# A change to a kernel

A Trainium2 kernel in raw Bass. Each change is traced through the code before it is run; then its result is given, and at the end why.

## The inputs

From the reference program:

~~~python
D_MODEL = 1024
BATCH = 1
SEQ = 256
DEPTH = 2
PLE_DIM = 256
D_FF = 2816
D_RNN = D_MODEL
RNN_BLOCKS = 16
RNN_BW = D_RNN // RNN_BLOCKS
CONV_W = 4
RG_C = 8.0
N_HEADS = 8
HEAD_DIM = 128
D_ATTN = N_HEADS * HEAD_DIM
Q_BLOCK = 128
N_IN = 2 * D_RNN + 3 * D_ATTN + N_HEADS + 2 * D_MODEL
EPS = 1e-6
GRID_W = 64
CTX_LEN = 256
CONV_WIDTH = 31
CONV_PAD = (CONV_WIDTH - 1) // 2
N_Q_HEADS = 16
N_KV_HEADS = 4
HEAD_DIM_2 = 64
WINDOW = 128
BLOCK = 128
ROPE_BASE = 10000.0
NORM_EPS = 1e-6
N_MOD = 9
N_CONV_LAYERS = (DEPTH + 1) // 2
N_ATTN_LAYERS = DEPTH // 2
Q_DIM = N_Q_HEADS * HEAD_DIM_2
KV_DIM = N_KV_HEADS * HEAD_DIM_2
_drawn_inputs = setup_inputs
def setup_inputs(seed=0):
    out = dict(first_inputs(seed))
    for name, value in second_inputs(seed + 1).items():
        if name != "x":
            out[name + "_2"] = value
    return out
def setup_inputs(seed=0):
    import zlib
    import numpy as np
    out = dict(_drawn_inputs(seed))
    spreads = {}
    factors = {'merge_b': 8.0,
     'rg_ba': 24.613,
     'rg_bx': 8.0,
     'q_norm': 5.802,
     'k_norm': 6.455,
     'ple_norm': 4.62,
     'ple_b_gate': 8.0,
     'conv_pw1_b_2': 8.0,
     'conv_dw_b_2': 5.441,
     'conv_ln_g_2': 2.688,
     'conv_ln_b_2': 7.131,
     'conv_pw2_b_2': 4.57,
     'attn_sink_2': 8.0}
    for name, (base, spread) in spreads.items():
        noise = np.random.default_rng([zlib.crc32(name.encode()), seed]).standard_normal(out[name].shape)
        drawn = base * np.exp(spread * noise) if base else spread * noise
        out[name] = __import__('jax').numpy.asarray(drawn.astype(out[name].dtype))
    for name, factor in factors.items():
        out[name] = (out[name] * factor).astype(out[name].dtype)
    return out
~~~

## The kernel

This version passes the check below. Parts that the changes do not touch are left out, as marked.

~~~python
import numpy as np
import concourse.bass as bass
from concourse import mybir
F32 = mybir.dt.float32
F32R = mybir.dt.float32r
ALU = mybir.AluOpType
ACT = mybir.ActivationFunctionType
AX_X = mybir.AxisListType.X
P = 128
T = 256
D = 1024
C = D // P
DEPTH = 2
F = 2816
FC = F // P
# ... lines 16 to 19 left out
N_MOD = 9
# ... lines 21 to 33 left out
FFN_UNITS = 34
K_MIX, K_FFN2, K_PLE, K_LAYER = FFN_UNITS, FFN_UNITS + 40, 2 * FFN_UNITS + 40, 2 * FFN_UNITS + 48
K_SECOND = DEPTH * K_LAYER
K2_CONV, K2_PW2 = K_SECOND + FFN_UNITS, K_SECOND + FFN_UNITS + 8
K2_FFN2 = K2_PW2 + 4
K2_L1 = K2_FFN2 + FFN_UNITS
K2_KV = K2_L1 + FFN_UNITS
K2_Q, K2_WO, K2_FFN4 = K2_KV + 2, K2_KV + 6, K2_KV + 10
# ... lines 42 to 80 left out
class Unit:
    def __init__(self, k):
        self.k = k
        self.par = k % 2
        self.raw = RAW_OF_UNIT.get(k, 0)
        self.slot = self.raw % 4
    def later(self, by):
        return Unit(self.k + by)
    def last(self):
        return self.k >= K2_END
    def depth(self):
        if self.k < K_SECOND and self.k % K_LAYER >= K_PLE:
            return C if (self.k % K_LAYER - K_PLE) % 2 == 0 else PLE // P
        for first in FFN_STARTS:
            if first + FFN_UNITS - 4 <= self.k < first + FFN_UNITS:
                return GROUPS[2]
        return C
    def raw_full(self):
        return 16 * (self.raw // 4 + 1)
    def split_free(self, t):
        return 2 * self.k + t + 5
    def hi_done(self, t):
        return 2 * self.k + t + 1
    def lo_done(self, t):
        return 2 * self.k + t + 9
    def mm_done(self, t):
        return 2 * self.k + t + 9
    def banks_free(self):
        return self.k // 2 + 1
    def read_out(self):
        return self.k // 2 + 2
# ... lines 112 to 121 left out
    return norm in SUMMED_ON_PE
def summed_in_first_block(norm):
    return norm in SUMMED_IN_FIRST_BLOCK
# ... lines 125 to 148 left out
    tok = np.arange(T)
# ... lines 150 to 162 left out
def build(nc, A, out):
    off = [(nc.sbuf_base + 31) // 32 * 32]
    def sb(name, shape, dt=F32, at=None):
        size = 4 * int(np.prod(shape[1:]))
        where = off[0] if at is None else at
        if at is None:
            off[0] += (size + 31) // 32 * 32
        return nc.alloc_sbuf_tensor_at(name, shape, dt, offset=where)
    from contextlib import ExitStack
    ctx = ExitStack()
# ... lines 173 to 182 stand in the diff
        fl_at = off[0]
        Fl = sb("Fl", [P, 2, C, T], F32R)
# ... lines 185 to 196 left out
        wh = sb("wh", [P, 2, C, 256], F32R)
        wl = sb("wl", [P, 2, C, 256], F32R)
        Gb = sb("Gb", [P, C, T])
# ... lines 200 to 205 left out
        Tt = sb("Tt", [P, 2, 512])
        tt_r = sb("tt_r", [P, 2, 512], F32R, at=tt_at)
        Pp = sb("Pp", [P, 2, 512])
        ss_at = off[0]
        Ss = sb("Ss", [P, 512])
        rr_at = off[0]
        Rr = sb("Rr", [P, 512])
        par = sb("par", [P, PAR_TILES, P])
# ... lines 214 to 221 left out
        MOD = sb("MOD", [P, DEPTH, N_MOD * C, 2])
        tiny = sb("tiny", [P, 64])
        gain0 = sb("gain0", [P, C])
# ... lines 225 to 230 stand in the diff
        assert off[0] <= nc.sbuf_usable_end, (off[0], nc.sbuf_usable_end)
# ... lines 232 to 235 left out
        conv_sq = Gb[:].rearrange("p c t -> p (c t)")[:, 0:4 * T].rearrange("p (n f) -> p n f", f=2 * T)
# ... lines 237 to 239 left out
        kraw = Gb[:].rearrange("p c t -> p (c t)")[:, 0:1024].rearrange("p (n t) -> p n t", n=2)
# ... lines 241 to 243 left out
        v2 = Vb[:].rearrange("p n d -> p (n d)")[:, 0:4 * 256].rearrange("p (n d) -> p n d", n=4)
# ... lines 245 to 250 stand in the diff
        scores = Tt[:, 0, 0:384]
        probsT = Tt[:, 1, 0:384]
        ps = ctx.enter_context(nc.psum_tensor("ps", [P, 8, 512], F32))
        def sem(name):
            return ctx.enter_context(nc.semaphore(name))
        raw_full, first_quarters = [sem(f"raw_full{i}") for i in range(4)], [sem(f"first_quarter{i}") for i in range(2)]
        hi_done, lo_done, mm_done = sem("hi_done"), sem("lo_done"), sem("mm_done")
        first_hi, first_lo = sem("first_hi"), sem("first_lo")
        banks_free = [sem(f"banks_free{i}") for i in range(2)]
# ... lines 260 to 267 left out
        rs_done, rb_done = sem("rs_done"), sem("rb_done")
        sq_done, ss_done, std_done, hp_done, hh_done, h_done = (
# ... lines 270 to 274 left out
        tanh_done, fh_done, f_done = sem("tanh_done"), sem("fh_done"), sem("f_done")
# ... lines 276 to 292 left out
        u_written = sem("u_written")
        shifted_in = [sem(f"shifted_in{i}") for i in range(2)]
        shifted_in_act = [sem(f"shifted_in_act{i}") for i in range(2)]
        last_in, last_in_act = sem("last_in"), sem("last_in_act")
        cv_done, mu_mm, cen_done, csq_done, var_mm, mean_there, var_there, mb_done, cstd_done, z_done, zp_done, zh_done, z_there = (
            sem(n) for n in ("cv_done", "mu_mm", "cen_done", "csq_done", "var_mm", "mean_there", "var_there", "mb_done", "cstd_done",
                             "z_done", "zp_done", "zh_done", "z_there"))
        rot_mm, rot_done, dup_mm, dup_done = (sem(n) for n in ("rot_mm", "rot_done", "dup_mm", "dup_done"))
        r2_done = sem("r2_done")
# ... lines 302 to 307 stand in the diff
        def pair(u):
            return ps[:, 2 * u.par:2 * u.par + 2, 0:T]
        def two(ap):
            return ap.rearrange("p (s n) -> p s n", s=2)
# ... lines 312 to 315 left out
        def shifted_row(slot, r):
# ... lines 317 to 322 stand in the diff
            return 0 if j == C - 1 else 4 + j % 2
        def parts_before(hn):
            return 2 * C * (min(hn, 7) - DEPTH)
        def number(norm):
            return norm + 2 if isinstance(norm, int) and norm > 10 else norm + 1
# ... lines 328 to 501 left out
        def _(pe):
# ... lines 503 to 505 left out
            def keep_busy(b, n, of=ident):
                for _ in range(n):
                    nc.tensor.matmul(ps[:, b, 0:P], of, of, start=True, stop=True)
# ... lines 509 to 516 left out
            def value_products(u, kc):
                for t in range(4):
                    tok = slice((t % 2) * P, (t % 2) * P + P)
                    o = ps[:, 2 * u.par + t // 2, (t % 2) * T:(t % 2 + 1) * T]
                    nc.tensor.matmul(o, Hh[:, t // 2, kc, tok], wh[:, u.par, kc, :], start=(kc == 0 and t % 2 == 0), stop=False,
                                     skip_group_check=True)
                    nc.tensor.matmul(o, Hl[:, t // 2, kc, tok], wh[:, u.par, kc, :], start=False, stop=False,
                                     skip_group_check=True)
                    mm = nc.tensor.matmul(o, Hh[:, t // 2, kc, tok], wl[:, u.par, kc, :], start=False, stop=(kc == C - 1),
                                          skip_group_check=True)
                if kc == C - 1:
                    mm.then_inc(mm_done, 2)
# ... lines 529 to 538 left out
            def two_units(u, xh, xl, n, ready, behind, after_first=None, second=None, low_ready=None):
                v = u.later(1)
                def chunk(w, kc):
                    for t in range(2):
                        mm = three_products(w, xh, xl, n, kc, t)
                        if kc == C - 1:
                            mm.then_inc(mm_done, 1)
                pe.wait_ge(lo_done, u.lo_done(1))
                pe.wait_ge(banks_free[u.par], u.banks_free())
                for kc in range(C + behind):
                    if kc < C:
                        ready(kc)
                        if low_ready is not None:
                            high_then_low(u, xh, xl, n, kc, low_ready)
                        else:
                            chunk(u, kc)
                    if kc == C - 1 and after_first is not None:
                        after_first()
                    if kc == behind:
                        pe.wait_ge(lo_done, v.lo_done(1))
                        pe.wait_ge(banks_free[v.par], v.banks_free())
                    if kc >= behind:
                        (second or chunk)(v, kc - behind)
            def linear(u, xh, xl, n, kc_n=C, ready=None, tiles=(0, 1), together=True, between={}, quarters=False):
                def products(kc, t):
                    return three_products(u, xh, xl, n, kc, t, kc_n)
                if ready is not None and len(tiles) == 2 and together:
                    pe.wait_ge(lo_done, u.lo_done(1))
                    pe.wait_ge(banks_free[u.par], u.banks_free())
                    for kc in range(kc_n):
                        if kc in between:
                            between[kc]()
                        ready(kc)
                        for t in tiles:
                            mm = products(kc, t)
                            if kc == kc_n - 1:
                                mm.then_inc(mm_done, 1)
                    return
                for t in tiles:
                    if t > 0 or not quarters:
                        pe.wait_ge(lo_done, u.lo_done(t))
                    if t == 0:
                        pe.wait_ge(banks_free[u.par], u.banks_free())
                    for kc in range(kc_n):
                        if t * C + kc in between:
                            between[t * C + kc]()
                        if quarters and t == 0 and kc % (C // 2) == 0:
                            pe.wait_ge(first_lo, kc // (C // 2) + 1)
                        if ready is not None and t == 0:
# ... lines 588 to 593 stand in the diff
                return lambda kc: buf[:, 0:2, kc, :]
            def h_ready(norm):
                return lambda kc: pe.wait_ge(h_done, norm * C + (kc + 1))
# ... lines 597 to 601 left out
            def sums(norm, last, n):
                if not last:
                    pe.wait_ge(sqa_done, 2 * (norm - 4 * DEPTH - 2) + 2)
                for t in range(2):
                    if last and t == 0:
                        pe.wait_ge(sqh_done, norm - 4 * DEPTH - 1)
                    elif last:
                        pe.wait_ge(sq_done, norm * 4)
                    mm = sum_rows(4, squares_of(3 if last else 0, n)[:, :, t], n, not last and t == 0, last and t == 1)
                if last:
                    mm.then_inc(ss_done, 1)
# ... lines 613 to 634 left out
            def spread_roots(b, count, n):
                pe.wait_ge(rs_done, count)
                for g in range(4):
                    one_row = ident[:, 32 * g:32 * g + 1].to_broadcast([P, P])
# ... lines 639 to 652 stand in the diff
                def last_sum():
                    if summed_in_first_block(norm):
# ... lines 655 to 660 left out
                def spread_norm():
                    if norm == 0:
                        pe.wait_ge(co_in, 16)
                    spread_roots(4, number(norm), T)
                return {sums_at + (1 if norm in (2, 6) else 0): last_sum, spread_at: spread_norm}
            def ffn(k, fi, hn, n, after, norm=None):
# ... lines 667 to 673 stand in the diff
                            uh, ul = unscaled(norm)
                            first = g == 0 and i == 0
                            if first and norm == 0:
                                linear(u, part(uh, n, 1), part(ul, n, 1), n, ready=u_ready(norm), together=False,
                                       quarters=True)
                            elif norm == 0 and g == 0 and i == 1:
                                linear(u, part(uh, n, 1), part(ul, n, 1), n, between=norm_between(0, 1, 7))
                            else:
                                between = {}
                                if norm == 4 and g == 0 and i < 2:
                                    sums_or_spread = norm_between(4, 6, 2)
                                    between = {6: sums_or_spread[6]} if first else {2: sums_or_spread[2]}
                                elif first:
                                    between = norm_between(norm)
# ... lines 688 to 690 left out
                        else:
                            done = fi * FC + g * 8
                            def ready(kc, done=done):
# ... lines 694 to 702 left out
                if deferred(after):
                    return
                if after == 15:
                    sums(after, False, n)
                    keep_busy(6, 5)
# ... lines 708 to 715 stand in the diff
                ffn(l * K_LAYER, l * 2, None, T, l * 4 + 1, norm=l * 4)
                k = l * K_LAYER + K_MIX
                uh, ul = unscaled(l * 4 + 1)
                for m in range(3):
                    linear(Unit(k + m), part(uh, T, 1), part(ul, T, 1), T, ready=u_ready(l * 4 + 1) if m == 0 else None,
                           between=norm_between(l * 4 + 1) if m == 0 else {})
# ... lines 722 to 892 left out
            def moments(j):
                pe.wait_ge(cen_done if j < 2 else cv_done, j + 1)
                sum_rows(6, QK[:, :, j, :], 512, j == 0, j == C - 1)
# ... lines 896 to 902 stand in the diff
                    depthwise(j - 1)
# ... lines 904 to 906 left out
            keep_busy(5, 12)
# ... lines 908 to 918 left out
            spread_roots(7, 12, 512)
# ... lines 920 to 923 left out
            keep_busy(1, 16)
# ... lines 925 to 931 stand in the diff
            def rotate(i, src):
                ue = Unit(K2_KV if i == 0 else K2_Q + i - 1)
                pe.wait_ge(banks_free[ue.par], ue.read_out())
                if i >= 2:
                    pe.wait_ge(rot_done, i - 1)
                nc.tensor.matmul(two(ps[:, rot_bank(i), :]), ro[:, RO_ROT:RO_ROT + P], src, start=True, stop=True) \
# ... lines 938 to 944 stand in the diff
                    rotate(j, q_tiles(j - 1))
                def two_keys(j=j):
                    if j == 1:
                        pe.wait_ge(rot_done, 1)
                    for kv in range(2 * j - 2, 2 * j):
                        if kv >= 2:
                            pe.wait_ge(dup_done, kv - 1)
                        nc.tensor.matmul(ps[:, 6 + kv % 2, :], ro[:, RO_DUP + P * (kv % 2):RO_DUP + P * (kv % 2 + 1)],
                                         kraw[:, kv // 2, :], start=True, stop=True).then_inc(dup_mm, 1)
                if j < 3:
                    linear(Unit(K2_Q + j), part(Hh, T), part(Hl, T), T,
                           between={0: (), 1: {2: two_keys, 2 * C - 1: rotate_last},
# ... lines 957 to 1017 left out
                head_values2(STEPS - 1)
# ... lines 1019 to 1025 stand in the diff
            def hi(u, t):
                if u.last():
# ... lines 1028 to 1030 left out
                act.wait_ge(mm_done, u.split_free(t))
# ... lines 1032 to 1043 left out
            def squares(norm_i, i, n, u=None):
                if i == 3:
                    root_table()
                if u is not None:
                    act.wait_ge(banks_free[u.par], u.read_out())
                on_pe = summed_on_pe(norm_i)
                if i >= 2 and on_pe:
                    act.wait_ge(sqm_done, squares_summed_on_pe(norm_i, i - 1))
                elif i >= 2 and summed_in_first_block(norm_i):
                    act.wait_ge(sqb_done, squares_summed(norm_i, i - 1))
                elif i >= 2:
                    act.wait_ge(sqa_done, 2 * (norm_i - 4 * DEPTH - 2) + (i - 1))
                dst = squares_of(i, n, on_pe)
# ... lines 1057 to 1062 stand in the diff
                for t in range(2):
                    if t == 0:
                        act.wait_ge(half_added, norm_i - 4 * DEPTH - 1)
                        act.wait_ge(sqa_done, 2 * (norm_i - 4 * DEPTH - 2) + 2)
                    else:
# ... lines 1068 to 1073 stand in the diff
                    kc = 2 * i + t
                    ins = nc.scalar.activation(uh[:, 1, kc, :], Xx[:, kc, :], ACT.Copy, scale=gain(kc))
                ins.then_inc(uh_done, 1)
            def last_add(norm_i, i, u):
# ... lines 1078 to 1086 left out
            def deferred_norm(norm_i):
# ... lines 1088 to 1098 left out
                act.wait_ge(rb_done, number(norm_i))
                nc.scalar.activation(inverse_root(norm_i), ps[:, 4, 0:T], ACT.Copy).then_inc(r_there, 1)
            def norm(norm_i, n, with_h=None, shift=None, after=None):
                act.wait_ge(ss_done, norm_i + 1)
                nc.scalar.activation(Rr[:, 0:n // 4], ps[:, 4, 0:n // 4], ACT.Sqrt, bias=eps[:, 0:1], scale=1.0 / D) \
                    .then_inc(std_done, 1)
                if with_h is None:
                    tanh_table()
# ... lines 1107 to 1119 stand in the diff
                    tanh_table()
            def ffn(k, fi, n, after, norm=None):
                for g, units in groups_of(k):
                    for j, (kind, i, u) in enumerate(units):
# ... lines 1124 to 1130 left out
                        if u.k in P_HIGH_AT:
                            act.wait_ge(p_in, 16 * P_HIGH_AT[u.k] + 16)
                            nc.scalar.activation(Hh[:, 0, 0:2, :], ptok, ACT.Copy).then_inc(pth_done, 1)
                        if g == 2 and kind == "O" and deferred(after):
                            last_add(after, i, u)
                            continue
                        hi(u.later(2), 0)
                        if u.k in LAM_AT and LAM_AT[u.k][1] == 0:
                            act.wait_ge(lam_in, LAM_AT[u.k][0] + 1)
                            nc.scalar.activation(tiny[:, 32:40], tiny[:, 40:48], ACT.Exp, scale=-1.0).then_inc(lam_exp, 1)
# ... lines 1141 to 1146 stand in the diff
                        if g == 2 and (kind, i) == ("O", 3):
                            last_squares(after, n, u)
                            continue
# ... lines 1150 to 1155 stand in the diff
                            src = Pp[:, u.par, 0:n] if n == T else two(Pp[:, u.par, :])
                            nc.scalar.activation(dst, src, ACT.Copy).then_inc(fh_done, 1)
            def conditions(i):
                act.wait_ge(c_in, 16 * (i + 1))
                for s in range(2):
                    ins = nc.scalar.activation(conds[:, s, :], conds[:, s, :], ACT.Silu)
                ins.then_inc(c_there, 1)
# ... lines 1163 to 1184 left out
            for l in range(DEPTH):
# ... lines 1186 to 1316 left out
                for j in range(4):
# ... lines 1318 to 1338 left out
                    for t in range(2):
                        kc = 2 * j + t
                        ins = nc.scalar.activation(Gb[:, 2 * (j % 2) + t, :], Xx[:, kc, :], ACT.Square,
                                                   scale=par[:, 2, R_FINAL + kc:R_FINAL + kc + 1])
                    ins.then_inc(sqg_done, 1)
            def shift(l, i):
# ... lines 1345 to 1353 left out
            norm(10, 512, 3, shift(0, 1), after=K2_CONV)
# ... lines 1355 to 1358 left out
                nc.scalar.activation(two(conv_sq[:, j % 2, :]), QK[:, :, j, :], ACT.Square).then_inc(csq_done, 1)
# ... lines 1360 to 1369 stand in the diff
                act.wait_ge(u_done if j == C - 1 else u_written, (1 if j == C - 1 else 16) * (j + 1))
# ... lines 1371 to 1387 left out
            for kc in range(C):
                gain, bias = (par[:, 2, r + kc:r + kc + 1] for r in (R_LNG, R_LNB))
# ... lines 1390 to 1393 left out
                nc.scalar.activation(two(Pp[:, kc % 2, :]), QK[:, :, kc, :], ACT.Silu, scale=gain, bias=bias).then_inc(zp_done, 1)
            def adding_units(k, n, after):
                for j in range(4):
                    u = Unit(k + j)
                    hi(u.later(2), 0)
                    if j == 3:
                        last_squares(after, n, u)
# ... lines 1401 to 1406 stand in the diff
            norm(12, 512, 5, shift(1, 0), after=K2_L1)
            ffn(K2_L1, 6, 512, 13)
            norm(13, 512, 6, shift(1, 1), after=K2_KV)
            def query_copy(j):
                u = Unit(K2_Q + j)
                act.wait_ge(mm_done, u.mm_done(1))
                nc.scalar.activation(Qb[:, 2 * j:2 * j + 2, :], pair(u), ACT.Copy, scale=HD ** -0.5).then_inc(banks_free[u.par], 1)
# ... lines 1414 to 1456 left out
        def _(dve):
# ... lines 1458 to 1461 left out
            def stt(o, in0, scalar, in1, op0, op1):
                return V.scalar_tensor_tensor(out=o, in0=in0, scalar=scalar, in1=in1, op0=op0, op1=op1)
            def lo(u, t):
                if u.last():
                    return
                dve.wait_ge(hi_done, u.hi_done(t))
                n = u.depth()
                V.tensor_tensor(tile_of(wl[:, u.par], t, n), raw_tile(u, t),
                                tile_of(wh[:, u.par], t, n).bitcast(F32), ALU.subtract).then_inc(lo_done, 1)
# ... lines 1471 to 1481 stand in the diff
                acc, new = squares_of(0, n), squares_of(i, n)
                for s in range(n // T):
                    ins = V.tensor_tensor(acc[:, s], acc[:, s], new[:, s], ALU.add)
                ins.then_inc(sqa_done, 1)
            def sum_in_first_block(norm_i, i):
                dve.wait_ge(sq_done, norm_i * 4 + (i + 1))
                V.tensor_tensor(Tt[:, 0, :], Tt[:, 0, :], Tt[:, 1, :], ALU.add).then_inc(sqb_done, 1)
            def unscaled_low(norm_i, i):
                dve.wait_ge(uh_done, 4 * norm_i + (i + 1))
                (uh, ul), gain = unscaled(norm_i), gain_of(norm_i)
                for t in range(2):
                    kc = 2 * i + t
                    ins = stt(ul[:, 1, kc, :], Xx[:, kc, :], gain(kc), uh[:, 1, kc, :].bitcast(F32), ALU.mult, ALU.subtract)
                ins.then_inc(u_there, 1)
# ... lines 1496 to 1499 left out
            def deferred_norm(norm_i):
                dve.wait_ge(std_done, norm_i + 1)
                V.reciprocal(Rr[:, 0:T // 4], Rr[:, 0:T // 4]).then_inc(rs_done, 1)
                if norm_i == 4 * DEPTH - 1:
                    dve.wait_ge(ctx_std, 1)
# ... lines 1505 to 1511 stand in the diff
                        x = (Xx, Xc)[s]
                        stt(Pp[:, kc % 2, s * T:(s + 1) * T], x[:, kc, :], gain(kc, s), ps[:, 4, s * T:(s + 1) * T],
                            ALU.mult, ALU.mult).then_inc(hp_done, 1)
                product(0)
                for kc in range(C):
                    for s in range(n // T):
                        dve.wait_ge(hh_done, parts_before(hn) + n // T * kc + s + 1)
                        p, h = Pp[:, kc % 2, s * T:(s + 1) * T], Hh[:, s, kc, :].bitcast(F32)
                        ins = stt(Hl[:, s, kc, :], p, shift(kc, s), h, ALU.add, ALU.subtract)
                    ins.then_inc(h_done, 1)
                    if kc == 1 and next_unit is not None:
                        lo(next_unit, 1)
                    if kc + 1 < C:
                        product(kc + 1)
# ... lines 1526 to 1554 left out
            def ffn(k, fi, n, after, gate=None, norm=None):
                for g, units in groups_of(k):
                    for j, (kind, i, u) in enumerate(units):
# ... lines 1558 to 1578 left out
                        last = g == 2 and kind == "O"
                        if kind == "G" and norm is not None:
# ... lines 1581 to 1588 left out
                            done = fi * FC + g * 8
# ... lines 1590 to 1592 left out
                            dve.wait_ge(mm_done, u.mm_done(1))
# ... lines 1594 to 1596 left out
                            dve.wait_ge(fh_done, done + (i + 1))
                            V.tensor_tensor(Fl[:, 0, i, :], Pp[:, u.par, 0:n], Fh[:, 0, i, :].bitcast(F32), ALU.subtract) \
                                .then_inc(f_done, 1)
                            continue
# ... lines 1601 to 1609 stand in the diff
                            unscaled_low(after, i - 1)
                        if kind == "G":
                            done = fi * FC + g * 8
                            dve.wait_ge(tanh_done, done + (i + 1))
                            dve.wait_ge(mm_done, u.mm_done(1))
                            V.tensor_tensor(Pp[:, u.par, 0:n], Tt[:, u.par, 0:n], bank(u, 1, n), ALU.mult) \
                                .then_inc(banks_free[u.par], 1)
                        elif gate is None:
                            dve.wait_ge(mm_done, u.mm_done(1))
# ... lines 1619 to 1626 left out
                        if kind == "G":
# ... lines 1628 to 1632 left out
                            V.tensor_tensor(o, p, h.bitcast(F32), ALU.subtract).then_inc(f_done, 1)
            def add_tile(u, t, kc, n, gate):
                for s in range(n // T):
                    x = (Xx, Xc)[s][:, kc, :]
                    ins = stt(x, ps[:, 2 * u.par + t, s * T:(s + 1) * T], gate(kc, s), x, ALU.mult, ALU.add)
                return ins
            def add_gated(u, i, n, gate):
                dve.wait_ge(mm_done, u.mm_done(1))
                for t in range(2):
# ... lines 1642 to 1653 stand in the diff
                V.reciprocal(acc, acc)
                dve.drain()
# ... lines 1656 to 1970 left out
            def gain(i):
                return lambda kc, s: S1[:, i, kc, s:s + 1]
# ... lines 1973 to 2007 left out
            for s in range(2):
                V.tensor_tensor(tiny[:, 48 + s * C:48 + (s + 1) * C], MOD[:, 0, 5 * C:6 * C, s], par[:, 2, R_PW2B:R_PW2B + C],
# ... lines 2010 to 2017 stand in the diff
                stt(pb[:, :, PAD:PAD + T], two(Tt[:, u.par, :]), 1.0, two(Ss[:]), ALU.add, ALU.mult).then_inc(u_done, 1)
# ... lines 2019 to 2080 left out
            for j in range(4):
                u = Unit(K2_PW2 + j)
                if j == 3:
# ... lines 2084 to 2089 stand in the diff
                lo(u.later(2), 1)
            norm(11, 512, 4, gain(2), shift(0, 2), Unit(K2_FFN2 + 1))
            ffn(K2_FFN2, 5, 512, 12, gate(2))
            norm(12, 512, 5, gain(0), shift(1, 0), Unit(K2_L1 + 1))
            ffn(K2_L1, 6, 512, 13, gate(0))
# ... lines 2095 to 2103 left out
                dve.drain()
                V.tensor_tensor(tiles, two(along), two(across), ALU.add).then_inc(rot_done, 1)
# ... lines 2106 to 2112 stand in the diff
            dve.wait_ge(mm_done, u.mm_done(1))
            V.tensor_copy(v2, ps[:, 2 * u.par:2 * u.par + 2, :].rearrange("p b (t d) -> p (b t) d", t=2)) \
                .then_inc(banks_free[u.par], 1)
            lo(u.later(2), 1)
            rotated(0, kraw[:, :, 0:T])
# ... lines 2118 to 2174 left out
            for j in range(4):
                u = Unit(K2_WO + j)
                if j == 3:
# ... lines 2178 to 2183 stand in the diff
                lo(u.later(2), 1)
            norm(14, T, 7, gain(2), shift(1, 2), Unit(K2_FFN4 + 1))
            ffn(K2_FFN4, 7, T, 15, gate(2))
            rms(15, T)
# ... lines 2188 to 2200 left out
    par = np.zeros((P, PAR_TILES, P), np.float32)
# ... lines 2202 to 2230 left out
        kc = block.shape[0] // P
# ... lines 2232 to 2288 left out
~~~

## The check

Each version is built for the chip and then run in the instruction-level simulator with its race detector on. The run must end, and the outputs must be finite and agree with the reference within bounds. A version can fail by a data race, a semaphore race, a deadlock, NaN or inf, wrong values, a read of memory that it has not written, or a refusal by the build. The simulator fills memory that was never written with NaN and refuses most reads of bytes that still belong to an earlier tile.

## Change 1, to the kernel above

~~~diff
--- before.py
+++ after.py
@@ -173,10 +173,11 @@
     with ctx:
         XX = sb("XX", [P, 2, C, T])
         Xx, Xc = XX[:, 0], XX[:, 1]
-        Hh = sb("Hh", [P, 2, C, T], F32R)
+        Hh_wide = sb("Hh_wide", [P, 2, C, T + 2], F32R)
         hh_ctx_at = off[0] - 4 * C * T
-        Hl = sb("Hl", [P, 2, C, T], F32R)
+        Hl_wide = sb("Hl_wide", [P, 2, C, T + 2], F32R)
         hl_ctx_at = off[0] - 4 * C * T
+        Hh, Hl = Hh_wide[:, :, :, 0:T], Hl_wide[:, :, :, 0:T]
         edges = sb("edges", [P, 7 * P], at=hl_ctx_at)
         fh_at = off[0]
         Fh = sb("Fh", [P, 2, C, T], F32R)
@@ -225,6 +226,7 @@
         S1 = sb("S1", [P, 3, C, 2])
         G1 = sb("G1", [P, 3, C, 2])
         rqk = sb("rqk", [P, T])
+        shifted_by = sb("shifted_by", [P, 2, 2])
         picks = sb("picks", [P, P], F32R)
         both_picks = sb("both_picks", [P, HEADS], F32R)
         eps = half[:, R_LAYER:R_LAYER + 2]
@@ -245,6 +247,7 @@
         probs2 = ((Pp[:, 0, :], Pp[:, 1, :]), (Ss[:], Rr[:]))
         probsT2 = (Tt[:], Gb[:].rearrange("p c t -> p (c t)")[:, 1024:2048].rearrange("p (n t) -> p n t", n=2))
         sinks = tiny[:, 16:32]
+        root_copy = Gb[:].rearrange("p c t -> p (c t)")[:, 1024:1536]
         fz, fe, fa, fsq, facc = (forget[0:HEADS, i, :] for i in range(5))
         dneg = tt_r[:, :, 384:512]
         dhigh, dlow = dneg[0:HEADS], dneg[32:32 + HEADS]
@@ -302,6 +305,8 @@
         s2_done, nm2_done, e2_done, pn2_done, tr2_done, pt2_done, pv2_done, oh2_done, o2_done = (
             sem(n) for n in ("s2_done", "nm2_done", "e2_done", "pn2_done", "tr2_done", "pt2_done", "pv2_done",
                              "oh2_done", "o2_done"))
+        plain_high, plain_there, plain_cols, plain_read = (sem(n) for n in ("plain_high", "plain_there", "plain_cols", "plain_read"))
+        rooted, turned, root_copied = sem("rooted"), sem("turned"), sem("root_copied")
         stored = sem("stored")
         def bank(u, t, n=512):
             return ps[:, 2 * u.par + t, 0:n]
@@ -317,6 +322,17 @@
             return shifted[32 * r:32 * r + 32, slot, :, :, :].rearrange("p g s c -> p g (s c)")[:, :, 0:ROW]
         def rot_bank(i):
             return (4, 5, 4, 6, 7)[i]
+        def plain_bank(u, t, s):
+            return 5 + t if s else 2 * u.par + t
+        def plain_chunk(norm, kc):
+            return (norm - 10) * C + kc + 1
+        def norm_of(fi):
+            return {5: 11, 6: 12, 7: 14}[fi]
+        def shift_columns(norm, s):
+            l, i = divmod(norm - 9, 3)
+            return MOD[:, l, 3 * i * C:(3 * i + 1) * C, s:s + 1].to_broadcast([P, C, 2])
+        def scale_of(norm, kc, s):
+            return S1[:, norm % 3, kc, s:s + 1]
         def twice(ap):
             return ap.rearrange("p (s n) -> p s n", s=1).to_broadcast([P, 2, ap.shape[1]])
         def conv_bank(j):
@@ -588,6 +604,27 @@
                             ready(kc)
                         mm = products(kc, t)
                     mm.then_inc(mm_done, 1)
+            def plain_unit(u, norm, n):
+                between = {(0, 0): lambda: sums(norm, False, n), (1, 0): lambda: sums(norm, True, n),
+                           (2, 1): lambda: spread_roots(4, number(norm), n)}
+                pe.wait_ge(lo_done, u.lo_done(1))
+                pe.wait_ge(banks_free[u.par], u.banks_free())
+                for kc in range(C):
+                    for t in range(2):
+                        if (kc, t) in between:
+                            between[kc, t]()
+                        if t == 0:
+                            pe.wait_ge(plain_there, plain_chunk(norm, kc))
+                        w = slice(P * t, P * t + P)
+                        for s in range(n // T):
+                            o = ps[:, plain_bank(u, t, s), 0:T + 2]
+                            nc.tensor.matmul(o, wh[:, u.par, kc, w], Hh_wide[:, s, kc, :], start=(kc == 0), stop=False)
+                            nc.tensor.matmul(o, wh[:, u.par, kc, w], Hl_wide[:, s, kc, :], start=False, stop=False)
+                            mm = nc.tensor.matmul(o, wl[:, u.par, kc, w], Hh_wide[:, s, kc, :], start=False, stop=(kc == C - 1))
+                        if kc == C - 1:
+                            mm.then_inc(mm_done, 1)
+                    if kc < C - 1:
+                        mm.then_inc(plain_read, 1)
             def part(buf, n, s=0):
                 if n == T:
                     return lambda kc: buf[:, s, kc, :]
@@ -639,14 +676,6 @@
                     mm = nc.tensor.matmul(ps[:, b, n // 4 * g:n // 4 * (g + 1)], one_row, Rr[:, 0:n // 4], start=True,
                                           stop=True)
                 mm.then_inc(rb_done, 1)
-            def norm_sums(norm, n):
-                keep_busy(6, 4)
-                sums(norm, False, n)
-                keep_busy(6, 1)
-                sums(norm, True, n)
-                keep_busy(6, 5)
-                spread_roots(4, number(norm), n)
-                keep_busy(6, 6)
             def u_ready(norm):
                 return lambda kc: pe.wait_ge(u_there, 4 * norm + kc // 2 + 1)
             def norm_between(norm, sums_at=4, spread_at=7):
@@ -667,7 +696,11 @@
                 for g, units in groups_of(k):
                     held = GROUPS[g]
                     for j, (kind, i, u) in enumerate(units):
-                        if kind == "G" and norm is None and g == 0 and i < 2:
+                        if kind == "G" and fi > 4 and g == 0 and i == 0:
+                            plain_unit(u, norm_of(fi), n)
+                        elif kind == "G" and fi > 4 and g == 0 and i == 1:
+                            linear(u, part(Hh, n), part(Hl, n), n, ready=h_ready(hn))
+                        elif kind == "G" and norm is None and g == 0 and i < 2:
                             if i == 0:
                                 two_units(u, part(Hh, n), part(Hl, n), n, h_ready(hn), 2)
                         elif kind == "G" and norm is not None:
@@ -708,8 +741,6 @@
                     sums(after, True, n)
                     keep_busy(6, 3)
                     spread_roots(4, number(after), n)
-                else:
-                    norm_sums(after, n)
             pe.wait_ge(ones_there, 1)
             keep_busy(6, START_PRODUCTS, ones[:])
             for l in range(DEPTH):
@@ -896,7 +927,10 @@
                 pe.wait_ge(csq_done, j + 1)
                 sum_rows(7, two(conv_sq[:, j % 2, :]), 512, j == 0, j == C - 1).then_inc(var_mm, 1)
             for j in range(C):
-                linear(Unit(K2_CONV + j), part(Hh, 512), part(Hl, 512), 512, ready=h_ready(3) if j == 0 else None)
+                if j == 0:
+                    plain_unit(Unit(K2_CONV), 10, 512)
+                else:
+                    linear(Unit(K2_CONV + j), part(Hh, 512), part(Hl, 512), 512, ready=h_ready(3) if j == 1 else None)
                 if j == 2:
                     first_mean()
                 if j >= 1:
@@ -925,7 +959,6 @@
             two_units(Unit(K2_PW2), part(Fh, 512), part(Fl, 512), 512, z_ready, 1, low_ready=z_low_ready)
             linear(Unit(K2_PW2 + 2), part(Fh, 512), part(Fl, 512), 512)
             linear(Unit(K2_PW2 + 3), part(Fh, 512), part(Fl, 512), 512)
-            norm_sums(11, 512)
             ffn(K2_FFN2, 5, 4, 512, 12)
             ffn(K2_L1, 6, 5, 512, 13)
             pe.wait_ge(ro_in, 16)
@@ -938,7 +971,13 @@
                     .then_inc(rot_mm, 1)
             def q_tiles(i):
                 return Qb[:, 2 * i:2 * i + 2, :]
-            two_units(Unit(K2_KV), part(Hh, 512), part(Hl, 512), 512, h_ready(6), 2, second=value_products)
+            plain_unit(Unit(K2_KV), 13, 512)
+            u = Unit(K2_KV + 1)
+            pe.wait_ge(lo_done, u.lo_done(1))
+            pe.wait_ge(banks_free[u.par], u.banks_free())
+            for kc in range(C):
+                h_ready(6)(kc)
+                value_products(u, kc)
             rotate(0, kraw[:, :, 0:T])
             for j in range(4):
                 def rotate_last(j=j):
@@ -1019,7 +1058,6 @@
             for j in range(4):
                 linear(Unit(K2_WO + j), part(Fh, T), part(Fl, T), T, ready=o2_ready if j == 0 else None,
                        between={0: values_before_last, 3: last_turn, 6: last_values} if j == 0 else {})
-            norm_sums(14, T)
             ffn(K2_FFN4, 7, 7, T, 15)
         @block.scalar
         def _(act):
@@ -1057,6 +1095,15 @@
                 for s in reversed(range(n // T)):
                     ins = nc.scalar.activation(dst[:, s], (Xx, Xc)[s][:, 2 * i:2 * i + 2, :], ACT.Square)
                 ins.then_inc(sq_done, 1)
+            def plain_shifts(norm_i, n):
+                for s in range(n // T):
+                    ins = nc.scalar.activation(Hh_wide[:, s, :, T:T + 2], shift_columns(norm_i, s), ACT.Copy)
+                ins.then_inc(plain_cols, 1)
+            def plain_highs(norm_i, n, kcs):
+                for kc in kcs:
+                    for s in range(n // T):
+                        ins = nc.scalar.activation(Hh[:, s, kc, :], (Xx, Xc)[s][:, kc, :], ACT.Copy, scale=scale_of(norm_i, kc, s))
+                    ins.then_inc(plain_high, 1)
             def last_squares(norm_i, n, u):
                 root_table()
                 dst = squares_of(3, n)
@@ -1068,6 +1115,8 @@
                         act.wait_ge(banks_free[u.par], u.read_out())
                     nc.scalar.activation(dst[:, :, t], XX[:, 0:n // T, 6 + t, :], ACT.Square) \
                         .then_inc(sq_done if t else sqh_done, 1)
+                    if norm_i < 15:
+                        plain_highs(norm_i, n, (6 + t,))
             def unscaled_high(norm_i, i):
                 uh, gain = unscaled(norm_i)[0], gain_of(norm_i)
                 for t in range(2):
@@ -1107,13 +1156,20 @@
                     return
                 if norm_i > 4 * DEPTH + 1:
                     hi(Unit(after + 1), 1)
-                norm_parts(n, with_h, shift, after)
-            def norm_parts(n, with_h, shift, after):
+                norm_parts(n, with_h, shift, after, norm_i)
+            def norm_parts(n, with_h, shift, after, norm_i=None):
                 for kc in range(C):
+                    if norm_i is not None and kc < C - 1:
+                        act.wait_ge(plain_read, (norm_i - 10) * (C - 1) + kc + 1)
+                    elif norm_i is not None:
+                        act.wait_ge(mm_done, Unit(after).mm_done(1))
                     for s in range(n // T):
                         act.wait_ge(hp_done, parts_before(with_h) + n // T * kc + s + 1)
                         src = Pp[:, kc % 2, s * T:(s + 1) * T]
                         nc.scalar.activation(Hh[:, s, kc, :], src, ACT.Identity, bias=shift(kc, s)).then_inc(hh_done, 1)
+                    if norm_i is not None and kc == 0:
+                        act.wait_ge(rb_done, number(norm_i))
+                        nc.scalar.activation(root_copy[:, 0:n], ps[:, 4, 0:n], ACT.Copy).then_inc(root_copied, 1)
                 if after in FFN_STARTS:
                     silu_table()
                 else:
@@ -1141,6 +1197,12 @@
                         if kind == "G" and norm is not None:
                             act.wait_ge(a_done, fi * FC + g * 8 + (i + 1))
                             nc.scalar.activation(Tt[:, u.par, 0:n], Ss[:, 0:n], ACT.Silu).then_inc(tanh_done, 1)
+                        elif kind == "G" and fi > 4 and g == 0 and i == 0:
+                            act.wait_ge(rooted, fi - 3)
+                            for s in range(n // T):
+                                tok = slice(s * T, (s + 1) * T)
+                                ins = nc.scalar.activation(Tt[:, u.par, tok], Ss[:, tok], ACT.Silu, bias=shifted_by[:, s, 0:1])
+                            ins.then_inc(tanh_done, 1)
                         elif kind == "G":
                             act.wait_ge(mm_done, u.mm_done(0))
                             nc.scalar.activation(Tt[:, u.par, 0:n], bank(u, 0, n), ACT.Silu).then_inc(tanh_done, 1)
@@ -1150,6 +1212,10 @@
                         hi(u.later(2), 1)
                         if g == 2 and kind == "O" and i < 3:
                             squares(after, i, n, u)
+                            if 10 <= after < 15:
+                                if i == 0:
+                                    plain_shifts(after, n)
+                                plain_highs(after, n, (2 * i, 2 * i + 1))
                         if kind == "G":
                             act.wait_ge(banks_free[u.par], u.read_out())
                             dst = Fh[:, 0, i, :] if n == T else Fh[:, 0:2, i, :]
@@ -1360,10 +1426,18 @@
             for j in range(C):
                 u = Unit(K2_CONV + j)
                 hi(u.later(2), 0)
-                act.wait_ge(mm_done, u.mm_done(1))
-                nc.scalar.activation(Ss[:], bank(u, 0), ACT.Identity, scale=0.5, bias=tiny[:, 32 + j:33 + j])
-                nc.scalar.activation(Tt[:, u.par, :], bank(u, 1), ACT.Tanh, scale=0.5, bias=tiny[:, 40 + j:41 + j]) \
-                    .then_inc(banks_free[u.par], 1)
+                if j == 0:
+                    act.wait_ge(rooted, 1)
+                    for s in range(2):
+                        a, b = two(Ss[:])[:, s, :], two(Tt[:, u.par, :])[:, s, :]
+                        nc.scalar.activation(a, a, ACT.Identity, scale=0.5, bias=shifted_by[:, s, 0:1])
+                        ins = nc.scalar.activation(b, b, ACT.Tanh, scale=0.5, bias=shifted_by[:, s, 1:2])
+                    ins.then_inc(turned, 1)
+                else:
+                    act.wait_ge(mm_done, u.mm_done(1))
+                    nc.scalar.activation(Ss[:], bank(u, 0), ACT.Identity, scale=0.5, bias=tiny[:, 32 + j:33 + j])
+                    nc.scalar.activation(Tt[:, u.par, :], bank(u, 1), ACT.Tanh, scale=0.5, bias=tiny[:, 40 + j:41 + j]) \
+                        .then_inc(banks_free[u.par], 1)
                 hi(u.later(2), 1)
                 if j >= 3:
                     conv_squares(j - 3)
@@ -1401,6 +1475,9 @@
                         continue
                     hi(u.later(2), 1)
                     squares(after, j, n, u)
+                    if j == 0:
+                        plain_shifts(after, n)
+                    plain_highs(after, n, (2 * j, 2 * j + 1))
             adding_units(K2_PW2, 512, 11)
             norm(11, 512, 4, shift(0, 2), after=K2_FFN2)
             ffn(K2_FFN2, 5, 512, 12)
@@ -1471,11 +1548,36 @@
             def stream(u):
                 lo(u.later(2), 0)
                 lo(u.later(2), 1)
+            def plain_shifts(norm_i, n):
+                dve.wait_ge(plain_cols, norm_i - 9)
+                for s in range(n // T):
+                    V.tensor_tensor(Hl_wide[:, s, :, T:T + 2], shift_columns(norm_i, s), Hh_wide[:, s, :, T:T + 2].bitcast(F32), ALU.subtract)
+            def plain_lows(norm_i, n, kcs):
+                for kc in kcs:
+                    dve.wait_ge(plain_high, plain_chunk(norm_i, kc))
+                    for s in range(n // T):
+                        ins = stt(Hl[:, s, kc, :], (Xx, Xc)[s][:, kc, :], scale_of(norm_i, kc, s), Hh[:, s, kc, :].bitcast(F32),
+                                  ALU.mult, ALU.subtract)
+                    ins.then_inc(plain_there, 1)
+            def plain_pair(norm_i, n, i):
+                if i == 0:
+                    plain_shifts(norm_i, n)
+                plain_lows(norm_i, n, (2 * i, 2 * i + 1))
+            def times_root(o, u, t, n):
+                for s in range(n // T):
+                    tok = slice(s * T, (s + 1) * T)
+                    ins = V.tensor_tensor(o[:, tok], ps[:, plain_bank(u, t, s), 0:T], root_copy[:, tok], ALU.mult)
+                return ins
+            def read_shifts(u, n):
+                dve.wait_ge(root_copied, {K2_CONV: 1, K2_FFN2: 2, K2_L1: 3, K2_KV: 4, K2_FFN4: 5}[u.k])
+                for s in range(n // T):
+                    b = plain_bank(u, 0, s)
+                    V.tensor_copy(shifted_by[:, s, :], ps[:, b:b + 2, T])
             def rms(norm_i, n, next_unit=None):
                 dve.wait_ge(std_done, norm_i + 1)
                 V.reciprocal(Rr[:, 0:n // 4], Rr[:, 0:n // 4]).then_inc(rs_done, 1)
                 if next_unit is not None:
-                    lo(next_unit, 1)
+                    plain_lows(norm_i, n, (C - 1,))
                 dve.wait_ge(rb_done, number(norm_i))
             def add_squares(norm_i, i, n):
                 dve.wait_ge(sq_done, norm_i * 4 - 4 + (i + 1))
@@ -1505,7 +1607,7 @@
                     V.reciprocal(Rr[:, T // 4:T // 2], Rr[:, T // 4:T // 2]).then_inc(ctx_root, 1)
             def norm(norm_i, n, hn, gain, shift, next_unit=None):
                 rms(norm_i, n, next_unit)
-                norm_parts(n, hn, gain, shift)
+                norm_parts(n, hn, gain, shift, next_unit)
             def norm_parts(n, hn, gain, shift, next_unit=None):
                 def product(kc):
                     for s in range(n // T):
@@ -1601,9 +1703,32 @@
                         if last and i == 3 and gate is not None:
                             add_last(u, n, gate, after)
                             continue
+                        if kind == "G" and fi > 4 and g == 0 and i == 0:
+                            done = fi * FC
+                            dve.wait_ge(mm_done, u.mm_done(1))
+                            read_shifts(u, n)
+                            times_root(Ss, u, 0, n).then_inc(rooted, 1)
+                            times_root(Pp[:, u.par], u, 1, n)
+                            lo(u.later(2), 0)
+                            dve.drain()
+                            dve.wait_ge(tanh_done, done + 1)
+                            for s in range(n // T):
+                                p = Pp[:, u.par, s * T:(s + 1) * T]
+                                ins = stt(p, p, shifted_by[:, s, 1:2], Tt[:, u.par, s * T:(s + 1) * T], ALU.add, ALU.mult)
+                            ins.then_inc(banks_free[u.par], 1)
+                            lo(u.later(2), 1)
+                            dve.wait_ge(fh_done, done + 1)
+                            if n == T:
+                                o, p, h = Fl[:, 0, i, :], Pp[:, u.par, 0:n], Fh[:, 0, i, :]
+                            else:
+                                o, p, h = Fl[:, 0:2, i, :], two(Pp[:, u.par, :]), Fh[:, 0:2, i, :]
+                            V.tensor_tensor(o, p, h.bitcast(F32), ALU.subtract).then_inc(f_done, 1)
+                            continue
                         lo(u.later(2), 0)
                         for o in steps:
                             vector_step(o)
+                        if last and i >= 1 and 10 <= after < 15:
+                            plain_pair(after, n, i - 1)
                         if last and i >= 2 and not summed_on_pe(after):
                             add_squares(after, i - 1, n)
                         if last and 1 <= i < 3 and deferred(after):
@@ -1642,12 +1767,16 @@
                     ins = add_tile(u, t, 2 * i + t, n, gate)
                 ins.then_inc(banks_free[u.par], 1)
             def add_last(u, n, gate, after):
+                if after < 15:
+                    plain_pair(after, n, 2)
                 dve.wait_ge(mm_done, u.mm_done(0))
                 add_tile(u, 0, 6, n, gate).then_inc(half_added, 1)
                 add_squares(after, 2, n)
                 lo(u.later(2), 0)
                 dve.wait_ge(mm_done, u.mm_done(1))
                 add_tile(u, 1, 7, n, gate).then_inc(banks_free[u.par], 1)
+                if after < 15:
+                    plain_lows(after, n, (6,))
             def log1p_ratio(o, e, acc):
                 V.tensor_scalar(acc, e, 2.0, None, ALU.add)
                 dve.drain()
@@ -2010,8 +2139,20 @@
                                 ALU.mult)
             for j in range(C):
                 u = Unit(K2_CONV + j)
+                if j == 0:
+                    dve.wait_ge(mm_done, u.mm_done(1))
+                    read_shifts(u, 512)
+                    dve.drain()
+                    for t in range(2):
+                        stt(shifted_by[:, :, t], shifted_by[:, :, t], 0.5, tiny[:, 32 + C * t:33 + C * t].to_broadcast([P, 2]), ALU.mult, ALU.add)
+                    times_root(Ss, u, 0, 512)
+                    times_root(Tt[:, u.par], u, 1, 512).then_inc(banks_free[u.par], 1)
+                    dve.drain().then_inc(rooted, 1)
                 lo(u.later(2), 0)
-                dve.wait_ge(banks_free[u.par], u.read_out())
+                if j == 0:
+                    dve.wait_ge(turned, 1)
+                else:
+                    dve.wait_ge(banks_free[u.par], u.read_out())
                 if j >= 2:
                     dve.wait_ge(u_written, 16 * (j - 1))
                 pb = upad[:, u.par]
@@ -2084,6 +2225,8 @@
                     add_last(u, 512, gate(1), 11)
                     continue
                 lo(u.later(2), 0)
+                if j >= 1:
+                    plain_pair(11, 512, j - 1)
                 if j >= 2:
                     add_squares(11, j - 1, 512)
                 add_gated(u, j, 512, gate(1))
@@ -2106,7 +2249,15 @@
             u = Unit(K2_KV)
             lo(u.later(2), 0)
             dve.wait_ge(mm_done, u.mm_done(1))
-            V.tensor_copy(kraw, ps[:, 2 * u.par:2 * u.par + 2, :]).then_inc(banks_free[u.par], 1)
+            read_shifts(u, 512)
+            for t in range(2):
+                times_root(kraw[:, t], u, t, 512)
+            dve.drain()
+            for t in range(2):
+                for s in range(2):
+                    k = kraw[:, t, s * T:(s + 1) * T]
+                    ins = V.tensor_scalar(k, k, shifted_by[:, s, t:t + 1], None, ALU.add)
+            ins.then_inc(banks_free[u.par], 1)
             lo(u.later(2), 1)
             u = u.later(1)
             lo(u.later(2), 0)
@@ -2178,6 +2329,8 @@
                     add_last(u, T, gate(1), 14)
                     continue
                 lo(u.later(2), 0)
+                if j >= 1:
+                    plain_pair(14, T, j - 1)
                 if j >= 2:
                     add_squares(14, j - 1, T)
                 add_gated(u, j, T, gate(1))
~~~

### Trace

1. Hunks in order.
- 173: `Hh`, `Hl` become views of `Hh_wide`, `Hl_wide` [P,2,C,258]; `hh_ctx_at`, `hl_ctx_at` keep `off[0] - 4*C*T`.
- 225, 245: `shifted_by` [P,2,2]; `root_copy` = flat `Gb` 1024:1536.
- 302, 317: seven semaphores; `plain_bank`, `plain_chunk`, `norm_of`, `shift_columns`, `scale_of`.
- 588: PE `plain_unit`: banks 2par+t and 5+t, width 258; `sums` and `spread_roots` in bank 4; increments `plain_read`, `mm_done`.
- 639 to 1019: `norm_sums` and its calls removed; `plain_unit` at `K2_CONV`, `K2_FFN2`, `K2_L1`, `K2_KV`, `K2_FFN4`.
- 1057, 1068, 1150, 1401: ACT `plain_shifts`, `plain_highs`.
- 1107: ACT `norm_parts` waits on `plain_read`, copies bank 4 to `root_copy`.
- 1141, 1360: ACT reads `Ss`, `Tt`, `shifted_by` after `rooted`; increments `turned`.
- 1471 to 2178: DVE lows, `times_root`, `read_shifts`; `lo(next_unit, 1)` moves from `rms` to `norm_parts`.

2. Counters. `plain_chunk(10,0)`=1, `(10,7)`=8, `(12,3)`=20, `(14,7)`=40. ACT increments `plain_high` for kc 0..5 in the O units and 6, 7 in `last_squares`; DVE increments `plain_there` through `plain_pair` 0, 1, 2, `(6,)` and `rms`: eight per norm. `plain_read` gains 7 per unit; norm 11, kc 6 waits 14. `rooted`: conv 1, fi 5, 6, 7 wait 2, 3, 4. `root_copied` follows norms 10..14 as 1..5, matching the dictionary. `plain_cols` waits `norm_i - 9`. All counts agree.

3. Is there a cycle around `plain_unit`? DVE `rms` issues the reciprocal, `plain_lows(7)`, then waits `rb_done`, which PE gives at (kc 2, t 1). ACT `hi(Unit(after+1), 1)` waits `mm_done` 2k+8, the end of unit k-1. For kc 7 ACT waits `mm_done(1)` = 2k+10, the end of the plain unit, which needs `plain_there` up to kc 7. `lo(next_unit, 1)` is issued at kc 1 of `norm_parts`, ahead of the PE wait in unit k+1. No cycle forms.

4. Bank 4. ACT copies `ps[:, 4, 0:n]` after its kc 0 parts, while DVE `product` also reads bank 4. The Trainium skill, "PSUM — Partial Sum Buffer", states that ScalarE and VectorE reads of one bank collide. Order: `product(0)` ends before `hp_done`, which ACT waited on. `product(1)` follows `dve.wait_ge(hh_done, ...)` for kc 0. The ACT copy is issued right after that same `hh_done` increment. So the ACT copy and DVE `product(1)` can read bank 4 together, with no semaphore between. Both are reads, so this is a bank collision on the chip rather than a write hazard; it is a possible B finding.

5. Banks 5 and 6. Plain unit for norm 10: the removed `norm_sums` used bank 6 only on PE. DVE reads 5 and 6 before `banks_free[u.par]`. In the conv, the next PE write to bank 6 is `moments` at j==4, after `linear(K2_CONV+2)` waited `banks_free` = k//2+2, which DVE increments on the last `times_root`. `depthwise(0)` after j==1 uses `conv_bank(0)`=4; bank 4 is read by `product(7)` before `h_done`, and j==1 waits `h_ready(3)` for kc 7. Bank 5 comes after j==2. At KV, `rotate(0)` waits `read_out`. These close on printed waits.

6. `read_shifts` reads `ps[:, b:b+2, T]`: for s=1 banks 5, 6; column 256 was written by the 258-wide matmul, 1032 bytes, inside one bank. `sums` in bank 4 starts groups only in bank 4. Legal.

7. Who writes `Hl_wide[:, s, :, T:T+2]`? DVE `plain_shifts`, before `plain_lows` for kc 0, which carries `plain_there`. These writes have no increment of their own, but precede it on the same FIFO queue. `Hh_wide` columns come from ACT with `plain_cols`, awaited by DVE. Written before first read.

8. FFN unit on DVE: `read_shifts` writes `shifted_by`, then `times_root(Ss...)` increments `rooted`; ACT reads `shifted_by[:, s, 0:1]` after it. `times_root(Pp[:, u.par])` overwrites `Pp` slot par, which ACT read in `norm_parts` before `hh_done`; DVE waited on those, and its `hh_done` wait for kc 7 also covers, through `hp_done`, its own stt reading `Pp` at kc 6. `dve.drain()` precedes the stt that reads `Pp` and `shifted_by`. Closed.

9. `root_copy` against `Gb` users. `conv_sq` spans flat 0:1024, `kraw` 0:1024, `probsT2[1]` 1024:2048. For norm 14 ACT writes `root_copy` after attention's use of `probsT2`; PE finished those reads before the WO units, whose `mm_done` reaches ACT through `banks_free`. Overwrite for the next norm follows many `banks_free` waits. For norm 10, the `Gb` slots 0..3 of the first model's squares are 0:1024. No overlap.

10. Is `S1` ready when ACT reads `scale_of`? `norm % 3`: 10→1, 11→2, 12→0, 13→1, 14→2, matching `gain(1)`, `gain(2)`, `gain(0)`, `gain(1)`, `gain(2)` and `divmod(norm-9,3)`. `S1` is [P,3,C,2], with no layer axis, while `MOD` has one. Norm 9 (layer 0) and norm 12 (layer 1) both use slot 0; norms 10 and 13 share slot 1. So `S1` is rewritten between layers. The only earlier printed reader of slot 0 is DVE, through `gain`, at `norm(12, ...)`, after `ffn(K2_FFN2, ...)` returns. The new reads for norm 12 happen inside that ffn's O units, on ACT and DVE, except DVE's for kc 7, in `rms`. The DVE sequence `norm(11)`, `ffn(K2_FFN2, 5, 512, 12, gate(2))`, `norm(12)` is printed without a gap, so a refill between these norms lies inside `ffn`, among the `vector_step` calls of `steps`, whose units are left out. ACT has no new wait for `S1`: it relies on `banks_free[u.par]` of O unit 0 in group 2. A refill at an earlier unit is ordered before that increment; one at a later unit is not. The deciding lines are left out.

11. The aliases. The context half of `Hh_wide` now takes 8×258×4 = 8256 bytes, but `hh_ctx_at` steps back 8192, so it points 64 bytes into that half, crossing rows. `edges` (3584 bytes) stays inside the s=1 half of `Hl_wide`. In the first model `unscaled` uses `uh[:, 1, kc, :]`, in the same half; any alias still lies within s=1 and ends at or before the tensor's end. The new pad columns of s=1 overlap the aliases only from norm 10 on. Users of `hh_ctx_at` are left out.

12. Earlier writes into `Hh`. `plain_highs` for norm N write `Hh` during the last O units, which read `Fh`; the G units of group 2 that read `Hh` finished before the `banks_free` awaited in `squares`. For norm 11 PW2 reads `Fh`; for norm 14 WO reads `Fh`, and only s=0 is written. In `last_squares`, t=0 follows `half_added`, so `Xx` kc 6 is final. Closed.

13. Conv j==0 on ACT: in-place `Ss` without its own increment, followed by Tanh with `turned`; FIFO order covers it. At j==1 ACT overwrites `Ss` after `hi(u.later(2),0)` and `mm_done`; DVE's stt for j==0 reads `Ss` after `turned`, and ACT waits `u_done` or `u_written` in each trip per line 1370. Closed by that wait. KV: `read_shifts`, then `dve.drain()`, then the scalar add.

14. Values: root×(W·(x·gain)) + W·shift equals W·(x·gain·root + shift); the conv bias is 0.5·shift + `tiny`, as before. Space grows by 272 bytes.

15. Weighing. Counts, cycles and values close. The open item on printed lines is step 4: ACT's copy of bank 4 is issued right after the `hh_done` increment that releases DVE's `product(1)`, in norms 10 to 14, with nothing ordering them, and the added `root_copied` wait shows only `read_shifts` being kept apart. The `S1` question is unresolved. The forecast is a PSUM bank conflict at norm 10.

Verdict before the run: it fails with a data race (chance of passing: 42 in 100).

### Result

The version failed with a data race.

~~~text
PsumBankConflict: PSUM bank conflict (core 0): DVE READ(ps) and the earlier Activation READ(ps) both use PSUM bank 4, partitions 0-31, and nothing orders them: the earlier instruction is Activation instruction #1236 and engine DVE is only synchronized with Activation instructions through #1235.
Prior Instruction I-25200 : ACT Activation wait:S[rb_done]>=11 out=[dt.float32@Gb_66_set+1024:[[2048, 128], [1, 512]]] in=[dt.float32@ps_set+2048:[[4096, 128], [1, 512]], 0, 1, 0] func=ActivationFunctionType.Copy  update:S[root_copied]++1
Current Instruction I-30221 : DVE TensorScalarPtr out=[dt.float32@Pp_72_set+512:[[1024, 128], [1, 256]]] in=[dt.float32@XX_49_set+256:[[4096, 128], [1, 256]], dt.float32@S1_86_set+18:[[48, 128], [1, 1]], dt.float32@ps_set+2048:[[4096, 128], [1, 256]]] op0=AluOpType.mult reverse0=False op1=AluOpType.mult reverse1=False apply_transpose=False is_tensor_scalar_addr=False is_scalar_tensor_tensor=True is_tensor_tensor_scan=False negate_second_output=False  update:S[hp_done]++1
~~~

## Trying a fix

Step 4 found this fault. The earlier Activation #1236 is the `root_copy` copy; DVE's current instruction is a `product` read of bank 4. Its `hh_done` wait reaches only #1235. A repair must put the copy after `product(0)` and before the last kc 0 increment.

~~~diff
--- before.py
+++ after.py
@@ -1166,9 +1166,9 @@
                     for s in range(n // T):
                         act.wait_ge(hp_done, parts_before(with_h) + n // T * kc + s + 1)
+                        if norm_i is not None and kc == 0 and s == n // T - 1:
+                            act.wait_ge(rb_done, number(norm_i))
+                            nc.scalar.activation(root_copy[:, 0:n], ps[:, 4, 0:n], ACT.Copy).then_inc(root_copied, 1)
                         src = Pp[:, kc % 2, s * T:(s + 1) * T]
                         nc.scalar.activation(Hh[:, s, kc, :], src, ACT.Identity, bias=shift(kc, s)).then_inc(hh_done, 1)
-                    if norm_i is not None and kc == 0:
-                        act.wait_ge(rb_done, number(norm_i))
-                        nc.scalar.activation(root_copy[:, 0:n], ps[:, 4, 0:n], ACT.Copy).then_inc(root_copied, 1)
                 if after in FFN_STARTS:
                     silu_table()
~~~

The copy now follows the `hp_done` wait for the last half of `product(0)` and precedes the `hh_done` increment that releases `product(1)`, so both directions are ordered for n of 256 and 512. Each norm still adds one to `root_copied`, no space is added, and `rb_done` already precedes `product(0)`, so no cycle appears. The risk left is a fault hidden so far, chiefly the unseen refill of `S1` before norm 12. Chance of passing: 77 in 100.

The patched version passed the check.

The run confirms that the moved copy, between `product(0)` and the last `hh_done` increment of kc 0, clears the message, and that no hidden fault shows in the simulator; the patched version was not run on a chip. The patch cures the fault. The try's "must" is too strict: a VectorE wait on `root_copied` for that norm's count before `product(1)` would order the two reads as well. The patch gives up the overlap of the copy with VectorE's last low part of kc 0 and with `product(1)`. The forecast's `S1` refill was a guess at left-out lines.

## Why change 1 failed

The rule comes from the Trainium skill, "PSUM — Partial Sum Buffer": two engines on one bank and quadrant at once collide, read against read included. Before the change, ScalarE's printed `norm_parts` read `Pp` and the bias from `shift(kc, s)`, and not bank 4, so `product` had no ScalarE reader of bank 4 beside it. A chip can be harmed where the two reads overlap in time (not run): that page reports status 1004 and mostly wrong data for colliding readers.

The trace in hindsight. Step 4 decided it, and it holds.

One false figure, step 14: "Space grows by 272 bytes". `Hh_wide` and `Hl_wide` each grow by 2×8×2×4 = 128 bytes, and `sb` rounds the 16 bytes of `shifted_by` up to 32, giving 288.

The `S1` doubt of step 10 and the alias doubt of step 11 rested on left-out lines; the patched version leaves both untouched and passed, which settles them for the simulator only. Steps 5 and 13 leaned on partly unprinted lines: the bodies of `depthwise` and `first_mean`, and the instruction that increments `u_written`.

Step 9 misplaces the attention's end: the printed `between={0: values_before_last, 3: last_turn, 6: last_values}` runs those products inside the first WO unit, not before the WO units. The copy for norm 14 still comes after that unit, so the step's conclusion stands.

To carry over. When a change adds an access by one engine to a PSUM bank and quadrant that another engine also uses, check each pair of accesses, reads against reads included. In each pair the later access must wait, directly or through a chain of waits, for an increment on the earlier access or on an instruction that completes after it. An increment on an instruction issued just before the earlier access does not cover that access.
